# A change to a kernel

A Trainium2 kernel in Tile. Each change is traced through the code before it is run; then its result is given, and at the end why.

## The inputs

From the reference program:

~~~python
D_MODEL = 2048
BATCH = 1
SEQ = 256
DEPTH = 1
CHUNK = 64
Q_BLOCK = 128
EPS = 1e-6
MLA_HEADS = 8
MLA_Q_RANK = 512
MLA_KV_RANK = 512
MLA_NOPE = 128
MLA_ROPE = 64
MLA_V = 128
ROPE_THETA = 10000.0
MLA_WIDTH = MLA_HEADS * MLA_V
GLA_HEADS = 4
GLA_DK = 128
GLA_DV = 256
GLA_GATE_RANK = 16
GLA_GATE_NORMALIZER = 16.0
GLA_KEY = GLA_HEADS * GLA_DK
GLA_VAL = GLA_HEADS * GLA_DV
D_FF = 5632
N_MOD = 9
IN_SPLITS = (MLA_Q_RANK, MLA_KV_RANK, MLA_ROPE,
             GLA_KEY, GLA_KEY, GLA_VAL,
             GLA_GATE_RANK, GLA_VAL,
             D_MODEL, D_MODEL)
D_IN = sum(IN_SPLITS)
kernel_name = 'hybrid_mla_gla_macaron_adaln'
~~~

The reference program's inputs, by name, type and shape:

~~~text
x: float32 [1, 256, 2048]
c: float32 [1, 2048]
positions: int32 [1, 256]
w_ada: float32 [1, 2048, 18432]
b_ada: float32 [1, 18432]
g_ffn1: float32 [1, 2048]
w1_a: float32 [1, 2048, 5632]
w3_a: float32 [1, 2048, 5632]
w2_a: float32 [1, 5632, 2048]
g_mix: float32 [1, 2048]
w_in: float32 [1, 2048, 8272]
g_q_lat: float32 [1, 512]
w_uq: float32 [1, 512, 1536]
g_qn: float32 [1, 128]
g_qr: float32 [1, 64]
g_kv_lat: float32 [1, 512]
w_ukv: float32 [1, 512, 2048]
g_kn: float32 [1, 128]
g_kr: float32 [1, 64]
w_gk_up: float32 [1, 16, 512]
b_gk: float32 [1, 512]
g_gla: float32 [1, 256]
w_proj_a: float32 [1, 1024, 2048]
w_proj_b: float32 [1, 1024, 2048]
w_out: float32 [1, 2048, 2048]
g_ffn2: float32 [1, 2048]
w1_b: float32 [1, 2048, 5632]
w3_b: float32 [1, 2048, 5632]
w2_b: float32 [1, 5632, 2048]
g_final: float32 [1, 2048]
~~~

## The kernel

This version passes the check below. Parts that the changes do not touch are left out, as marked.

~~~python
import math
from contextlib import ExitStack, nullcontext
import numpy as np
import concourse.bass as bass
import concourse.tile as tile
from concourse import mybir
from concourse._compat import with_exitstack
F32 = mybir.dt.float32
F32R = mybir.dt.float32r
I32 = mybir.dt.int32
AF = mybir.ActivationFunctionType
ALU = mybir.AluOpType
AX = mybir.AxisListType
PSUM = bass.MemoryType.PSUM
P = 128
D = 2048
S = 256
TB = 2
KT = D // P
DFF = 5632
NC_FF = DFF // 512
H = 8
EPS = 1e-6
NEG = -3.0e38
MAGIC = 1.5 * 2.0 ** 23
INV2PI = [float.fromhex(v) for v in
# ... lines 27 to 32 stand in the diff
    PE, ACT, DVE, POOL, SP = nc.tensor, nc.scalar, nc.vector, nc.gpsimd, nc.sync
    const = ctx.enter_context(tc.tile_pool(name="const", bufs=1))
    wk = ctx.enter_context(tc.tile_pool(name="wk", bufs=2, reuse_waits="tile"))
    raws = ctx.enter_context(tc.tile_pool(name="raws", bufs=3, reuse_waits="tile"))
    hl = ctx.enter_context(tc.tile_pool(name="hl", bufs=6, reuse_waits="tile"))
    hTp = ctx.enter_context(tc.tile_pool(name="hTp", bufs=1, reuse_waits="tile"))
    psA = ctx.enter_context(tc.tile_pool(name="psA", bufs=2, space=PSUM, reuse_waits="tile"))
    psB = ctx.enter_context(tc.tile_pool(name="psB", bufs=4, space=PSUM, reuse_waits="tile"))
    def bank(name):
        return psB.tile([P, 512], F32, tag="bank", name=name)
    def acc_tile(name):
        return psA.tile([P, TB, 512], F32, tag="acc", name=name)
    def wkA(name):
        return wk.tile([P, 1024], F32, tag="wA", name=name)
# ... lines 47 to 55 stand in the diff
    rows = const.tile([P, 160], F32, name="rows")
    posi = const.tile([P, TB], I32, name="posi")
    ab = [const.tile([P, 2 * KT], F32, name=f"ab{i}") for i in range(3)]
    def rstd_of(dst, ss, n, width):
        t = wk.tile([P, 16], F32, tag="st", name="var", bufs=4)
        DVE.tensor_scalar(t[:, :width], ss, scalar1=1.0 / n, scalar2=EPS, op0=ALU.mult, op1=ALU.add)
        POOL.tensor_tensor(dst, t[:, :width], mhalf[:, :width], op=ALU.pow)
    def load_unit(ap, width=2048, pool=None):
        raw = pool() if pool else raws.tile([P, 2048], F32, tag="raw", name="raw")
        SP.dma_start(raw[:, :width], ap)
        return raw
    last_cast = [None]
    def split_raw(raw, src_cols, n):
        res = []
        per = max(1, (src_cols // n) // 2)
        k = 0
        while k * n < src_cols:
            w = min(per * n, src_cols - k * n)
            wh = hl.tile([P, 1024], F32R, tag="wh", name="wh")
            wl = hl.tile([P, 1024], F32R, tag="wl", name="wl")
            src = raw[:, k * n:k * n + w]
            last_cast[0] = ACT.copy(wh[:, :w], src)
            DVE.tensor_tensor(wl[:, :w], src, wh[:, :w].bitcast(F32), op=ALU.subtract)
            for q in range(w // n):
                res.append((wh[:, q * n:(q + 1) * n], wl[:, q * n:(q + 1) * n]))
            k += w // n
        return res
    def unit_parts(ap, nkt, n):
        return split_raw(load_unit(ap, nkt * n), nkt * n, n)
    def mm3(out, xh, xl, wh, wl, start, stop):
        PE.matmul(out, xh, wh, start=start, stop=False)
        PE.matmul(out, xh, wl, start=False, stop=False)
        PE.matmul(out, xl, wh, start=False, stop=stop)
    rate = [0.0, 0.0]
    def gemm(acc, units, n=512, tbm=None, mid=None, hook=None):
        total = sum(u[1] for u in units)
        tbm = tbm or (0, 0)
        i = 0
        held = []
        def run(tb, parts, i, xs, k0):
            for j, (wh, wl) in enumerate(parts):
                xh, xl = xs(k0 + j, tb)
                out = acc[tb][:, :n] if isinstance(acc, list) else acc[:, tb, :n]
                mm3(out, xh, xl, wh, wl, start=(i + j == 0), stop=(i + j == total - 1))
        for ui, (ap, nkt, k0, xs) in enumerate(units):
            if hook and ui in hook:
                hook[ui]()
            parts = unit_parts(ap, nkt, n)
            if tbm[0] <= ui < tbm[1]:
                held.append((parts, i, xs, k0))
                run(0, *held[-1])
                if ui == tbm[1] - 1:
                    if mid:
                        mid()
                    for h in held:
                        run(1, *h)
            else:
                for j, part in enumerate(parts):
                    if hook and j > 0 and ui + j / nkt in hook:
                        hook[ui + j / nkt]()
                    for tb in range(TB):
                        run(tb, [part], i + j, xs, k0 + j)
            i += nkt
            rate[1] += rate[0]
            while rate[1] >= 1.0:
                fill(1)
                rate[1] -= 1.0
        if hook and len(units) in hook:
            hook[len(units)]()
    ada_q = []
    ada_done = set()
    def ada_unit(c_bc, j, kt, pool=None):
        ada_done.add((j, kt))
        raw = load_unit(a["w_ada"][j, kt], pool=pool)
        dst = mod[:, j * 16 + kt:j * 16 + kt + 1]
        DVE.scalar_tensor_tensor(out=raw, in0=raw, scalar=1.0, in1=c_bc, op0=ALU.mult,
                                 op1=ALU.mult, accum_out=dst)
    def fill(k):
        while k > 0 and ada_q:
            ada_q.pop(0)()
            k -= 1
    def need(j, kt):
        while (j, kt) not in ada_done:
            fill(1)
# ... lines 140 to 166 stand in the diff
        need(3 * i, hi - 1)
        need(3 * i + 1, hi - 1)
        t = wk.tile([P, 16], F32, tag="st", name="modt", bufs=4)
        w = hi - lo
        DVE.tensor_tensor(ab[i][:, KT + lo:KT + hi], mod[:, sh + lo:sh + hi],
                          cols[:, C_BADA + sh + lo:C_BADA + sh + hi], op=ALU.add)
        DVE.tensor_tensor(t[:, :w], mod[:, sc + lo:sc + hi],
                          cols[:, C_BADA + sc + lo:C_BADA + sc + hi], op=ALU.add)
        DVE.scalar_tensor_tensor(out=ab[i][:, lo:hi], in0=t[:, :w], scalar=1.0,
                                 in1=cols[:, c_g + lo:c_g + hi], op0=ALU.add, op1=ALU.mult)
    def gate_rows(pool, i, scale, name):
        j = 3 * i + 2
        g = pool.tile([P, D], F32, tag="ring", name=name)
        have = set()
        def cols_of(kg):
            if kg not in have:
                have.add(kg)
                need(j, kg * 4 + 3)
                col = wk.tile([P, 16], F32, tag="st", name="gcol", bufs=4)
                k0 = j * 16 + kg * 4
                DVE.tensor_tensor(col[:, 0:4], mod[:, k0:k0 + 4],
                                  cols[:, C_BADA + k0:C_BADA + k0 + 4], op=ALU.add)
                if scale != 1.0:
                    DVE.tensor_scalar(col[:, 0:4], col[:, 0:4], scalar1=scale, scalar2=None, op0=ALU.mult)
                ps = bank("gate_ps")
                PE.transpose(ps[:4, :P], col[:, 0:4], ident)
                row = wk.tile([4, P], F32, tag="grow", name="gate_row", bufs=1)
                ACT.copy(row, ps[:4, :P])
                dst = a["scratch"][i, kg * 512:(kg + 1) * 512]
                POOL.dma_start(dst.rearrange("(k n) -> k n", k=4), row)
                POOL.dma_start(g[:, kg * 512:(kg + 1) * 512],
                               dst.rearrange("(o n) -> o n", o=1).to_broadcast([P, 512]))
            return g[:, kg * 512:(kg + 1) * 512]
        return cols_of
    ss_t = const.tile([P, TB, 4], F32, name="ss_t")
    rs_t = const.tile([P, TB], F32, name="rs_t")
    def sumsq_chunk(tb, n, eng=ACT):
        j = wkA("junk")
        xv, acc = x_sb[:, tb, n * 512:(n + 1) * 512], ss_t[:, tb, n:n + 1]
        if eng is ACT:
            ACT.activation(j[:, :512], xv, AF.Square, accum_out=acc)
        else:
            DVE.scalar_tensor_tensor(out=j[:, :512], in0=xv, scalar=1.0, in1=xv, op0=ALU.mult,
                                     op1=ALU.mult, accum_out=acc)
    def finish_rstd(tb):
        t = wk.tile([P, 16], F32, tag="st", name="ssum", bufs=4)
        DVE.tensor_reduce(t[:, 0:1], ss_t[:, tb, 0:3], axis=AX.X, op=ALU.add)
        DVE.tensor_scalar(t[:, 1:2], t[:, 0:1], scalar1=1.0 / D, scalar2=EPS, op0=ALU.mult, op1=ALU.add)
        DVE.tensor_scalar(t[:, 2:3], ss_t[:, tb, 3:4], scalar1=1.0 / D, scalar2=t[:, 1:2],
                          op0=ALU.mult, op1=ALU.add)
        POOL.tensor_tensor(rs_t[:, tb:tb + 1], t[:, 2:3], mhalf[:, 0:1], op=ALU.pow)
    def new_hT_tb(tb):
        return (hTp.tile([P, KT, P], F32R, tag=f"hTh{tb}", name="hTh"),
                hTp.tile([P, KT, P], F32R, tag=f"hTl{tb}", name="hTl"))
    def next_hT(i):
        hT = []
        def then(tb):
            hT.append(new_hT_tb(tb))
            for kg in range(4):
                with tc.high_priority() if kg == 0 else nullcontext():
                    norm_T(hT, i, tb, kg * 4, 4)
        return hT, then
    def new_hT():
        return [new_hT_tb(tb) for tb in range(TB)]
    def xs_of(hT):
# ... lines 232 to 244 stand in the diff
        hf = wkB("hf")
        for k in range(nk):
            kt = k0 + k
            o, s_ = hf[:, k * P:(k + 1) * P], ps[:, k * P:(k + 1) * P]
            if k % 2 == 0 and not early:
                DVE.tensor_scalar(o, s_, scalar1=ab[i][:, kt:kt + 1],
                                  scalar2=ab[i][:, KT + kt:KT + kt + 1], op0=ALU.mult, op1=ALU.add)
            else:
                ACT.activation(o, s_, AF.Identity, scale=ab[i][:, kt:kt + 1],
                               bias=ab[i][:, KT + kt:KT + kt + 1])
        hi = hT[tb][0][:, k0:k0 + nk, :]
        lo = hT[tb][1][:, k0:k0 + nk, :]
        hv = hf[:, :w].rearrange("p (k t) -> p k t", k=nk)
        ACT.copy(hi, hv)
        DVE.tensor_tensor(lo, hv, hi.bitcast(F32), op=ALU.subtract)
    def ffn_act(acc1, acc3):
        s = wkA("silu")
        sv = s.rearrange("p (t n) -> p t n", t=TB)
        ACT.activation(sv, acc1, AF.Silu)
        g = wkB("gact")
        DVE.tensor_tensor(g.rearrange("p (t n) -> p t n", t=TB), acc3, sv, op=ALU.mult)
        return g
    def ffn_gT(g, ring, name):
        gT = ring.tile([P, 2, 4, S], F32R, tag="ring", name=name)
        for kk in range(2):
            ps = bank("gT_ps")
            for k in range(2):
                for tb in range(TB):
                    c0 = tb * 512 + (kk * 2 + k) * P
                    PE.transpose(ps[:, k * S + tb * P:k * S + (tb + 1) * P], g[:, c0:c0 + P], ident)
            pv = ps.rearrange("p (k t) -> p k t", k=2)
            hi = gT[:, 0, kk * 2:kk * 2 + 2, :]
            ACT.copy(hi, pv)
            DVE.tensor_tensor(gT[:, 1, kk * 2:kk * 2 + 2, :], pv, hi.bitcast(F32), op=ALU.subtract)
        return gT
    def resid(acc, g, n, tbs, tail=False, then=None):
        with tc.high_priority() if tail and n == 3 else nullcontext():
            resid_ops(acc, g, n, tbs, tail)
# ... lines 283 to 285 left out
    def resid_ops(acc, g, n, tbs, tail):
        nt = len(tbs)
        t = wkA("res")
        tv = t[:, :nt * 512].rearrange("p (t n) -> p t n", t=nt)
        av = acc[tbs[0]].unsqueeze(1) if nt == 1 else acc
        DVE.tensor_tensor(tv, av, g(n).unsqueeze(1).broadcast_to([P, nt, 512]), op=ALU.mult)
        xv = x_sb[:, tbs[0]:tbs[0] + nt, n * 512:(n + 1) * 512]
        DVE.tensor_tensor(xv, xv, tv, op=ALU.add)
        for tb in tbs if tail else ():
            sumsq_chunk(tb, n)
            if n == 3:
                finish_rstd(tb)
    def add_product(units, g, n, tail, then, tbm, hook=None):
        g(n)
        if tail and n == 3:
            y = [bank("y0"), bank("y1")]
            gemm(y, units, tbm=tbm, mid=lambda: resid(y, g, n, [0], True, then))
            resid(y, g, n, [1], True, then)
        else:
            y = acc_tile("y")
            gemm(y, units, hook=hook)
            resid(y, g, n, [0, 1], tail)
    def ffn_down(w2, chunks, gTs, flush, g, tail, after=None, then=None):
        def xs_g(i):
            return lambda k, tb: (gTs[i][:, 0, k, tb * P:(tb + 1) * P],
                                  gTs[i][:, 1, k, tb * P:(tb + 1) * P])
        for n in range(4):
            add_product([(w2[c, n], 4, 0, xs_g(i)) for i, c in enumerate(chunks)], g, n, tail, then,
                        (len(chunks) - 3, len(chunks)), hook={2: flush} if n == 0 else None)
            if after:
                after(n)
    def up_units(w, c, xs):
        return [(w[kg, c], 4, kg * 4, xs) for kg in range(4)]
    def ffn_up(w1, w3, chunks, ring, xs, first=False):
        gTs, late = [], []
        def flush():
            while late:
                gTs.append(ffn_gT(late.pop(0), ring, "gT"))
        for c in chunks:
            a1 = acc_tile("a1")
            gemm(a1, up_units(w1, c, xs), tbm=(0, 3) if first and c == chunks[0] else None)
            flush()
            a3 = acc_tile("a3")
# ... lines 329 to 527 stand in the diff
            ACT.dma_start(rows[:, 0:128], a["rows"][:, 0:128].to_broadcast([P, 128]))
            ACT.dma_start(rows[:, 128:160], a["freq"].to_broadcast([P, 32]))
        rate[0] = RATE
        g_row = gate_rows(f1r, 0, 0.5, "ga1")
        ffn_down(a["w2_a"], list(range(NPRO)), gTs, lambda: gTs.append(ffn_gT(g_of.pop(NPRO - 1), f1r, "gT")), g_row, False)
        chunks = range(NPRO, NC_FF)
        gTs, flush = ffn_up(a["w1_a"], a["w3_a"], chunks, f1r, xs)
        mod_cols(1, 0, 16, C_GMX)
        hT, then = next_hT(1)
        ffn_down(a["w2_a"], list(chunks), gTs, flush, g_row, True, after=lambda n: fill(1000 if n == 2 else 0),
                 then=then)
        rate[0] = 0.0
    xs = xs_of(hT)
    def parts_T(dst_hi, dst_lo, src):
        ACT.copy(dst_hi, src)
        DVE.tensor_tensor(dst_lo, src, dst_hi.bitcast(F32), op=ALU.subtract)
    def v3(t, n=512):
        return t.rearrange("p (t n) -> p t n", t=TB)[:, :, :n]
    win = a["w_in"]
    def in_units(i):
        return [(win[kg, i], 4, kg * 4, xs) for kg in range(4)]
    I_KV, I_GA, I_GO, I_H, I_GB = 0, 1, 5, 7, 11
    with tc.tile_pool(name="mx", bufs=1, reuse_waits="tile") as mx:
# ... lines 551 to 553 left out
        with tc.tile_pool(name="mla", bufs=1, reuse_waits="tile") as ml:
            posf = ml.tile([P, TB], F32, name="posf")
            DVE.tensor_copy(posf, posi)
            scr = wkA("scr")
            part = lambda i: scr[:, i * 64:(i + 1) * 64]
            ang = part(0)
# ... lines 560 to 564 left out
            a2 = part(1)
            DVE.tensor_tensor(a2, ang, a1r.bitcast(F32), op=ALU.subtract)
            turn, tx, tr = part(2), part(3), part(4)
            def frac(dst, src):
                DVE.tensor_scalar(tr, src, scalar1=MAGIC, scalar2=None, op0=ALU.add)
                DVE.tensor_scalar(tr, tr, scalar1=-MAGIC, scalar2=None, op0=ALU.add)
                DVE.tensor_tensor(dst, src, tr, op=ALU.subtract)
# ... lines 572 to 574 left out
            for i, (src, j) in enumerate(terms):
# ... lines 576 to 580 left out
                else:
                    DVE.tensor_tensor(turn, turn, tx, op=ALU.add)
            frac(turn, turn)
            tbv = lambda t: t.rearrange("p (t f) -> p t f", t=TB)
            sn, cs, nsn = tbv(part(5)), tbv(part(6)), tbv(part(7))
            def sin_of(dst):
# ... lines 587 to 589 left out
                ACT.activation(dst.rearrange("p t f -> p (t f)"), tx, AF.Sin)
            sin_of(sn)
            DVE.tensor_scalar(turn, turn, scalar1=0.25, scalar2=None, op0=ALU.add)
# ... lines 593 to 595 left out
            scale = 192.0 ** -0.5
            gq = part(8)
            DVE.tensor_scalar(gq, rows[:, 0:64], scalar1=scale, scalar2=None, op0=ALU.mult)
            tabs = []
            for g in (gq, rows[:, 64:128]):
# ... lines 601 to 608 left out
                tabs.append((ta, tb_))
            gqk = ml.tile([P, 1], F32, name="gqk")
            DVE.scalar_tensor_tensor(out=gqk, in0=cols[:, C_GQN:C_GQN + 1], scalar=scale,
                                     in1=cols[:, C_GKN:C_GKN + 1], op0=ALU.mult, op1=ALU.mult)
            def latent(parts, c_g, name):
                junk = wkA("junk")
                ss = wk.tile([P, 16], F32, tag="st", name="lss", bufs=4)
                rs = ml.tile([P, TB], F32, tag="lrs", name="lrs", bufs=2)
# ... lines 617 to 629 left out
                def finish():
                    for kk in range(2):
# ... lines 632 to 638 left out
                        for k in range(2):
                            kt = kk * 2 + k
# ... lines 641 to 646 left out
            acc = acc_tile("lat")
# ... lines 648 to 650 left out
            for u in range(8):
                if u == 2:
                    kv_done()
                for j, (wh, wl) in enumerate(unit_parts(a["w_qc"][u], 2, 592)):
                    k = u * 2 + j
                    for tb in range(TB):
                        xh, xl = xs(k, tb)
# ... lines 658 to 672 left out
            kss = wk.tile([P, 16], F32, tag="st", name="kss", bufs=4)
# ... lines 674 to 694 left out
            def gate_a(n, hook):
                acc = acc_tile("ga")
# ... lines 697 to 699 left out
            def mla_pair(hp, k_hook):
# ... lines 701 to 708 left out
                kss = wk.tile([P, 16], F32, tag="st", name="kss", bufs=4)
                DVE.tensor_reduce(kss[:, 0:4], sk[:, :512].rearrange("p (g d) -> p g d", g=4),
                                  axis=AX.X, op=ALU.add)
# ... lines 712 to 721 left out
                st = {}
                def queries(hook):
# ... lines 724 to 728 left out
                    qss = wk.tile([P, 16], F32, tag="st", name="qss", bufs=4)
                    for tb in range(TB):
                        DVE.tensor_reduce(qss[:, tb * 2:tb * 2 + 2],
                                          sqv[:, tb, 0:256].rearrange("p (h d) -> p h d", h=2),
                                          axis=AX.X, op=ALU.add)
                        DVE.tensor_reduce(qss[:, 4 + tb * 2:6 + tb * 2],
                                          sqv[:, tb, 256:384].rearrange("p (h d) -> p h d", h=2),
                                          axis=AX.X, op=ALU.add)
# ... lines 737 to 757 left out
                def keys_T():
                    st["k"] = ml.tile([P, 2, S], F32, tag="kT", name="kT")
                    ACT.copy(flat(st["k"]), tr("kT_ps", kn, P))
                def queries_T():
                    st["q"] = ml.tile([P, 2, S], F32, tag="qT", name="qT")
# ... lines 763 to 776 left out
                        mxs = wk.tile([P, 16], F32, tag="st", name="mxs", bufs=4)
# ... lines 778 to 808 left out
            for hp in range(1, 4):
                parts = mla_pair(hp, {0: probs_T, 1: outputs})
# ... lines 811 to 816 left out
        for n in range(4):
            acc = acc_tile("pa")
# ... lines 819 to 822 left out
        with tc.tile_pool(name="late", bufs=1, reuse_waits="tile") as lt, ExitStack() as ctx2:
            c_bc = load_c(lt)
# ... lines 825 to 828 left out
            with tc.tile_pool(name="gla", bufs=1, reuse_waits="tile") as gl:
# ... lines 830 to 864 left out
                def gla_head(h, hook):
# ... lines 866 to 891 left out
                    st = gl.tile([P, 3, 256], F32, tag="st3", name="st3")
# ... lines 893 to 928 left out
                        gss = wk.tile([P, 16], F32, tag="st", name="gss", bufs=4)
# ... lines 930 to 956 left out
                def gate_b(n, hook=None):
                    acc = acc_tile("gb")
# ... lines 959 to 962 left out
                def proj_b(n, sb):
                    acc = acc_tile("pb")
# ... lines 965 to 974 left out
            mT = new_hT()
            def merge_T(kg):
                for tb in range(TB):
                    ps = bank("mT_ps")
                    for k in range(4):
                        PE.transpose(ps[:, k * P:(k + 1) * P],
                                     m_sb[:, tb, (kg * 4 + k) * P:(kg * 4 + k + 1) * P], ident)
                    parts_T(mT[tb][0][:, kg * 4:kg * 4 + 4, :], mT[tb][1][:, kg * 4:kg * 4 + 4, :],
# ... lines 983 to 988 left out
            lt2 = ctx2.enter_context(tc.tile_pool(name="late2", bufs=1, reuse_waits="tile"))
            g_row = gate_rows(lt2, 1, 1.0, "ga2")
            hT, then = next_hT(2)
            for n in range(4):
                if n == 3:
                    fill(1000)
                    mod_cols(2, 0, 16, C_GF2)
                add_product([(a["w_out"][kg, n], 4, kg * 4, xs_of(mT)) for kg in range(4)],
                            g_row, n, True, then, (1, 4), hook={1: lambda: merge_T(3)} if n == 0 else None)
            rate[0] = 0.0
    with tc.tile_pool(name="f2", bufs=1, reuse_waits="tile") as f2, \
            tc.tile_pool(name="f2r", bufs=7, reuse_waits="tile") as f2r:
        xs = xs_of(hT)
        c_bc = load_c(f2)
        q_ada(c_bc, 8)
        rate[0], rate[1] = 0.5, -4.0
        gTs, flush = ffn_up(a["w1_b"], a["w3_b"], range(6), f2r, xs, True)
        fill(1000)
        g_row = gate_rows(f2r, 2, 0.5, "ga3")
        ffn_down(a["w2_b"], list(range(6)), gTs, flush, g_row, False)
        chunks = range(6, NC_FF)
        gTs, flush = ffn_up(a["w1_b"], a["w3_b"], chunks, f2r, xs)
        gfin = f2.tile([P, D], F32, tag="cbc", name="gfin")
        ACT.dma_start(gfin, a["g_final"].to_broadcast([P, D]))
        def scale_g(n):
            if n < 3:
                for tb in range(TB):
                    xv = x_sb[:, tb, n * 512:(n + 1) * 512]
                    DVE.tensor_tensor(xv, xv, gfin[:, n * 512:(n + 1) * 512], op=ALU.mult)
        def finish(tb):
            r = rs_t[:, tb:tb + 1]
            part = lambda n: x_sb[:, tb, n * 512:(n + 1) * 512]
            DVE.scalar_tensor_tensor(out=part(3), in0=part(3), scalar=r, in1=gfin[:, 1536:2048],
                                     op0=ALU.mult, op1=ALU.mult)
            SP.dma_start(a["out"][tb, :, 1536:2048], part(3))
            ACT.mul(part(0), part(0), r)
            ACT.dma_start(a["out"][tb, :, 0:512], part(0))
            DVE.tensor_scalar(part(2), part(2), scalar1=r, scalar2=None, op0=ALU.mult)
            SP.dma_start(a["out"][tb, :, 1024:1536], part(2))
            ACT.mul(part(1), part(1), r)
            ACT.dma_start(a["out"][tb, :, 512:1024], part(1))
        ffn_down(a["w2_b"], list(chunks), gTs, flush, g_row, True, after=scale_g, then=finish)
def _units(w):
    K, N = w.shape
    return np.ascontiguousarray(
        w.reshape(K // 512, 4, 128, N // 512, 512).transpose(0, 3, 2, 1, 4)
    ).reshape(K // 512, N // 512, 128, 2048)
def _cols(v):
    return v.reshape(-1, 128).T
def _layout(i):
    f = {k: np.asarray(v) for k, v in i.items()}
    r = {"x": f["x"].reshape(TB, P, D), "c": f["c"].reshape(1, D)}
    r["pos"] = f["positions"].reshape(TB, P).T
    r["w_ada"] = f["w_ada"][0].T.reshape(9, KT, P, D)
    cols = np.concatenate([_cols(f[k][0]) for k in (
        "b_ada", "g_ffn1", "g_mix", "g_ffn2", "g_q_lat", "g_kv_lat", "g_qn", "g_kn")], axis=1)
    r["rows"] = np.concatenate([f[k][0] for k in ("g_qr", "g_kr", "g_gla")]).reshape(1, 384)
    r["g_final"] = f["g_final"].reshape(1, D)
    for k in ("w1_a", "w3_a", "w2_a", "w1_b", "w3_b", "w2_b", "w_proj_a", "w_proj_b", "w_out"):
        r[k] = _units(f[k][0])
    w = f["w_in"][0]
    q, kv, kr, gq, gk, gv, glr, go, ga, gb = np.split(
        w, np.cumsum([512, 512, 64, 512, 512, 1024, 16, 1024, 2048]), axis=1)
    heads = [p for h in range(4) for p in (gq[:, h * 128:(h + 1) * 128], gk[:, h * 128:(h + 1) * 128],
                                           gv[:, h * 256:(h + 1) * 256])]
    r["w_in"] = _units(np.concatenate([kv, ga, go] + heads + [gb], axis=1))
    qc = np.concatenate([q[:, :256], kr, q[:, 256:], glr], axis=1)
    r["w_qc"] = qc.reshape(8, 2, P, 592).transpose(0, 2, 1, 3).reshape(8, P, 1184)
    u = f["w_uq"][0].reshape(4, P, 4, 2, 192)
    u = np.concatenate([u[..., :128].reshape(4, P, 4, 256), u[..., 128:].reshape(4, P, 4, 128)], axis=-1)
    r["w_uq"] = u.transpose(2, 1, 0, 3).reshape(4, P, 4 * 384)
    r["w_ukv"] = f["w_ukv"][0].reshape(4, P, 4, 512).transpose(2, 1, 0, 3).reshape(4, P, 2048)
    r["w_gk"] = np.concatenate([f["w_gk_up"][0], f["b_gk"].reshape(1, 512)], axis=0)
    t = np.arange(P)
    same = (t[:, None] // 64) == (t[None, :] // 64)
# ... lines 1064 to 1071 stand in the diff
    import concourse.bacc as bacc
    from concourse.bass_utils import run_bass_kernel_spmd
    arrays = _layout(inputs)
    nc = bacc.Bacc("TRN2", target_bir_lowering=False, num_devices=1)
    aps = {k: nc.dram_tensor(f"in_{k}", v.shape, mybir.dt.from_np(v.dtype), kind="ExternalInput").ap()
           for k, v in arrays.items()}
    aps["out"] = nc.dram_tensor("out", (TB, P, D), F32, kind="ExternalOutput").ap()
    aps["scratch"] = nc.dram_tensor("scratch", (3, D), F32).ap()
    with tile.TileContext(nc) as tc:
        layer_kernel(tc, aps)
    r = run_bass_kernel_spmd(nc, [{f"in_{k}": v for k, v in arrays.items()}], core_ids=[0])
    return r.results[0]["out"].reshape(1, S, D)
~~~

## The check

Each version is built for the chip and then run in the instruction-level simulator with its race detector on. The run must end, and the outputs must be finite and agree with the reference within bounds. A version can fail by a data race, a semaphore race, a deadlock, NaN or inf, wrong values, a read of memory that it has not written, or a refusal by the build. The simulator fills memory that was never written with NaN and refuses most reads of bytes that still belong to an earlier tile. Tile gives a tile its slot at its first write; tiles of one tag take their slots in the order in which the code first writes them, while other ready work may be reordered; a deadlock over slots is found when the kernel is built.

## Change 1, to the kernel above

~~~diff
--- before.py
+++ after.py
@@ -27,6 +27,21 @@
           ("0x1.46p-3", "-0x1.9f2p-16", "-0x1.1b2p-30", "0x1.106p-44", "-0x1.6bp-57")]
 C_BADA, C_GF1, C_GMX, C_GF2, C_GQL, C_GKV, C_GQN, C_GKN = 0, 144, 160, 176, 192, 196, 200, 201
 R_GQR, R_GKR, R_GGLA, R_FREQ = 0, 64, 128, 384
+NPRO = 6
+GROUPS = (1, 5, 10)
+STARTS = [sum(GROUPS[:g]) for g in range(len(GROUPS))]
+EVERY = [(c, wi) for c in range(NPRO) for wi in range(2)]
+FRONT = [[], EVERY[-4:], EVERY[:4]]
+def opening_order():
+    slots = []
+    for gi, (k0, nk) in enumerate(zip(STARTS, GROUPS)):
+        by_row = nk - 2 if gi == len(GROUPS) - 1 else nk
+        last = FRONT[gi + 1] if gi + 1 < len(GROUPS) else []
+        slots += [(gi, *e, k0 + k) for k in range(by_row) for e in FRONT[gi]]
+        slots += [(gi, *e, k0 + k) for e in FRONT[gi] for k in range(by_row, nk)]
+        slots += [(gi, *e, k0 + k) for e in EVERY if e not in FRONT[gi] + last for k in range(nk)]
+        slots += [(gi, *e, k0 + k) for e in last for k in range(nk)]
+    return [slots[q:q + 4] for q in range(0, len(slots), 4)]
 @with_exitstack
 def layer_kernel(ctx: ExitStack, tc: tile.TileContext, a: dict):
     nc = tc.nc
@@ -47,9 +62,9 @@
     def wkB(name):
         return wk.tile([P, 1024], F32, tag="wB", name=name)
     x_sb = const.tile([P, TB, D], F32, name="x_sb")
-    small = const.tile([P, 588], F32, name="small")
-    cols, ident, tri, strict, ind = (small[:, 0:202], small[:, 202:330], small[:, 330:458],
-                                     small[:, 458:586], small[:, 586:588])
+    small = const.tile([P, 604], F32, name="small")
+    cT, ident, cols, tri, strict, ind = (small[:, 0:16], small[:, 16:144], small[:, 144:346], small[:, 346:474],
+                                         small[:, 474:602], small[:, 602:604])
     mhalf = const.tile([P, 16], F32, name="mhalf")
     POOL.memset(mhalf, -0.5)
     mod = const.tile([P, 144], F32, name="mod")
@@ -140,27 +155,32 @@
     def q_ada(c_bc, j):
         for kt in range(KT):
             ada_q.append(lambda kt=kt: ada_unit(c_bc, j, kt))
-    WARM = 16
     warm = []
+    pacc = []
+    def keep_warm(n):
+        for _ in range(n):
+            tc.keep_in_program_order(PE.matmul(warm[0], warm[1], warm[1], start=True, stop=True))
     def load_c(pool, first=False):
         c_bc = pool.tile([P, D], F32, tag="cbc", name="c_bc")
         if not first:
             ACT.dma_start(c_bc, a["c"].to_broadcast([P, D]))
             ACT.activation(c_bc, c_bc, AF.Silu)
             return c_bc
-        SP.dma_start(c_bc[0:1, :], a["c"])
+        SP.dma_start(small[:, 0:144], a["small"][:, 0:144])
         ones = wkA("ones")[:, :P]
         POOL.memset(ones, 1.0)
+        warm.extend([pacc[0][:, 0, 0:P], ones])
         ACT.activation(mod[:, 0:16], mhalf, AF.Silu)
-        ACT.activation(c_bc[0:1, :], c_bc[0:1, :], AF.Silu)
+        sT = wk.tile([P, 16], F32, tag="st", name="silu_c", bufs=4)
+        ACT.activation(sT, cT, AF.Silu)
+        keep_warm(6)
         for kg in range(4):
             ps = bank("c_ps")
-            PE.matmul(ps, ones[0:1, :], c_bc[0:1, kg * 512:(kg + 1) * 512], start=True, stop=True)
+            for k in range(4):
+                tc.keep_in_program_order(
+                    PE.transpose(ps[:, k * P:(k + 1) * P], sT[:, kg * 4 + k:kg * 4 + k + 1].broadcast_to([P, P]), ident))
             ACT.copy(c_bc[:, kg * 512:(kg + 1) * 512], ps)
-        ps = bank("warm")
-        for _ in range(WARM):
-            PE.matmul(ps[:, 0:P], ones, ones, start=True, stop=True)
-        warm.extend([ps, ones])
+        keep_warm(12)
         return c_bc
     def mod_cols(i, lo, hi, c_g):
         sh, sc = 3 * i * 16, (3 * i + 1) * 16
@@ -232,13 +252,16 @@
         return lambda k, tb: (hT[tb][0][:, k, :], hT[tb][1][:, k, :])
     def norm_T(hT, i, tb, k0, nk):
         mod_T(hT, i, tb, k0, nk, xn_T(tb, k0, nk))
-    def xn_T(tb, k0, nk):
+    last_xn = [None]
+    def xn_T(tb, k0, nk, in_order=False):
         w = nk * P
         xn = wkA("xn")
-        ACT.mul(xn[:, :w], x_sb[:, tb, k0 * P:k0 * P + w], rs_t[:, tb:tb + 1])
+        last_xn[0] = ACT.mul(xn[:, :w], x_sb[:, tb, k0 * P:k0 * P + w], rs_t[:, tb:tb + 1])
         ps = bank("xT")
         for k in range(nk):
-            PE.transpose(ps[:, k * P:(k + 1) * P], xn[:, k * P:(k + 1) * P], ident)
+            t = PE.transpose(ps[:, k * P:(k + 1) * P], xn[:, k * P:(k + 1) * P], ident)
+            if in_order:
+                tc.keep_in_program_order(t)
         return ps
     def mod_T(hT, i, tb, k0, nk, ps, early=False):
         w = nk * P
@@ -329,199 +352,179 @@
             gemm(a3, up_units(w3, c, xs))
             late.append(ffn_act(a1, a3))
         return gTs, flush
-    NPRO = 6
-    GROUPS = (3, 6, 7)
-    FRONT = ((0, 0), (0, 1), (1, 0))
     ADA_END = 5
     RATE = 0.75
     with tc.tile_pool(name="f1", bufs=1, reuse_waits="tile") as f1, \
             tc.tile_pool(name="f1r", bufs=7, reuse_waits="tile") as f1r:
+        raws_of = opening_order()
+        last_group = len(GROUPS) - 1
+        late, gTs, todo, g_of, silu_of, sums = [], [], [], {}, {}, {}
+        n_raw = [0]
+        def ramp_raw():
+            n_raw[0] += 1
+            n = n_raw[0]
+            ring = (n % 5 in (2, 4) if n < 10 else n % 4 == 0) and not late and not gTs
+            return (f1r.tile([P, 2048], F32, tag="ring", name="raw") if ring else
+                    raws.tile([P, 2048], F32, tag="raw", name="raw"))
+        pacc.extend([acc_tile("pacc"), acc_tile("pacc")])
         c_bc = load_c(f1, True)
-        for tb in range(TB):
-            for hf in range(2):
-                SP.dma_start(x_sb[:, tb, hf * 1024:(hf + 1) * 1024],
-                             a["x"][tb, :, hf * 1024:(hf + 1) * 1024])
-        SP.dma_start(small, a["small"])
-        for tb in range(TB):
-            for n in range(4):
-                sumsq_chunk(tb, n, DVE)
-            finish_rstd(tb)
-        hT = new_hT()
-        xs = xs_of(hT)
-        sums = []
-        gTs = []
-        starts = [sum(GROUPS[:g]) for g in range(len(GROUPS))]
-        raws_of, first_use = [], {}
-        for gi, nk in enumerate(GROUPS):
-            cw = [(c, wi) for c in range(NPRO) for wi in range(2) if (c, wi) not in FRONT]
-            step = 1 if gi == 0 else 2
-            slots = [(gi, c, wi, k) for q in range(0, nk, step) for c, wi in FRONT
-                     for k in range(q, min(q + step, nk))]
-            slots += [(gi, c, wi, k) for c, wi in cw for k in range(nk)]
-            per = len(FRONT) if gi == 0 else 4
-            head = len(FRONT) * nk
-            groups = [slots[q:min(q + per, head)] for q in range(0, head, per)]
-            groups += [slots[q:q + 4] for q in range(head, len(slots), 4)]
-            for grp in groups:
-                for _, c, wi, k in grp:
-                    first_use.setdefault(starts[gi] + k, len(raws_of))
-                raws_of.append(grp)
-        before = [sum(len(g) for g in raws_of[:r]) for r in range(len(raws_of) + 1)]
         for kt in range(KT):
             for j in (1, 0):
-                ada_q.append(lambda kt=kt, j=j: ada_unit(
-                    c_bc, j, kt, lambda: ramp_raw(f1r if kt < GROUPS[0] else None)))
+                ada_q.append(lambda kt=kt, j=j: ada_unit(c_bc, j, kt, ramp_raw))
         n_ada = len(ada_q)
         for j in (2, 3, 4, 5):
             q_ada(c_bc, j)
         n_all = len(ada_q)
-        marks = [(before[first_use[k]], 2 * (k + 1)) for k in range(GROUPS[0])]
-        for gi in range(1, len(GROUPS)):
-            k = starts[gi] + GROUPS[gi] - 1
-            marks.append((before[first_use[k]], 2 * (k + 1)))
-        marks.append((before[-1], n_ada + ADA_END))
+        fill(1)
+        for tb in range(TB):
+            SP.dma_start(x_sb[:, tb, :], a["x"][tb])
+        fill(1)
+        SP.dma_start(small[:, 144:604], a["small"][:, 144:604])
+        hT = new_hT()
+        xs = xs_of(hT)
+        early = (2, 3, 5, 6, 7, 9, 10, 12)
+        marks = [(len(early) - 1, early[-1]), (26, n_ada), (len(raws_of), n_ada + ADA_END)]
         def target(r):
-            b = before[r]
-            for (b0, n0), (b1, n1) in zip(marks, marks[1:]):
-                if b <= b1:
-                    return n0 + (n1 - n0) * (b - b0) / max(1, b1 - b0)
-            return marks[-1][1]
-        xnT = {}
-        blocks = []
-        for k0, nk in zip(starts, GROUPS):
-            blocks += [(k0, nk)] if nk <= 4 else [(k0 + q, min(2, nk - q)) for q in range(0, nk, 2)]
-        edges = [k0 + nk for k0, nk in blocks]
-        cast = [None]
-        hfs = {}
-        def issue_xT(upto):
-            while blocks and blocks[0][0] <= upto:
-                k0, nk = blocks.pop(0)
-                with tc.issue_after(cast[0].ins) if cast[0] else nullcontext():
-                    ps = [xn_T(tb, k0, nk) for tb in range(TB)]
-                for k in range(nk):
-                    xnT[k0 + k] = [p[:, k * P:(k + 1) * P] for p in ps]
-        lows = []
-        hdone = [0]
+            if r < len(early):
+                return early[r]
+            for (r0, n0), (r1, n1) in zip(marks, marks[1:]):
+                if r <= r1:
+                    return n0 + (n1 - n0) * (r - r0) // (r1 - r0)
+        xnT, hfs, lows = {}, {}, []
+        h_rows = [(k, 1) for k in range(6)] + [(k, 2) for k in range(6, KT, 2)]
+        def x_block(tb, k0):
+            ps = xn_T(tb, k0, 4, True)
+            for k in range(4):
+                xnT[k0 + k, tb] = ps[:, k * P:(k + 1) * P]
+            return ps
+        def keep_x(tb, k0, ps):
+            ACT.copy(x_sb[:, tb, k0 * P:(k0 + 4) * P], ps)
+            for k in range(4):
+                xnT.pop((k0 + k, tb))
         def h_tiles():
-            while True:
-                k0 = hdone[0]
-                n = 1 if k0 < GROUPS[0] else next((b1 - k0 for b1 in edges if b1 > k0), 1)
-                if k0 >= KT or any((j, k) not in ada_done for j in range(2) for k in range(k0, k0 + n)):
+            while h_rows:
+                k0, n = h_rows[0]
+                if any((j, k) not in ada_done for j in range(2) for k in range(k0, k0 + n)):
                     return
-                hdone[0] += n
+                h_rows.pop(0)
                 mod_cols(0, k0, k0 + n, C_GF1)
-                issue_xT(k0)
                 hf = wkB("hf")[:, :TB * n * P].rearrange("p (t k n) -> p t k n", t=TB, k=n)
-                for tb in range(TB):
-                    for k in range(n):
-                        ACT.activation(hf[:, tb, k], xnT[k0 + k][tb], AF.Identity,
-                                       scale=ab[0][:, k0 + k:k0 + k + 1],
-                                       bias=ab[0][:, KT + k0 + k:KT + k0 + k + 1])
+                for k in range(n):
+                    scale, bias = ab[0][:, k0 + k:k0 + k + 1], ab[0][:, KT + k0 + k:KT + k0 + k + 1]
+                    if (k0 + k, 0) in xnT:
+                        for tb in range(TB):
+                            with tc.issue_after(last_xn[0].ins):
+                                ACT.activation(hf[:, tb, k], xnT[k0 + k, tb], AF.Identity, scale=scale, bias=bias)
+                    else:
+                        ACT.activation(hf[:, :, k], x_sb[:, :, (k0 + k) * P:(k0 + k + 1) * P], AF.Identity,
+                                       scale=scale, bias=bias)
+                hfs[k0] = hf
+                if k0 < GROUPS[0]:
+                    continue
+                for tb in range(TB):
                     ACT.copy(hT[tb][0][:, k0:k0 + n, :], hf[:, tb])
                 lows.append((k0, n, hf))
-                hfs[k0] = hf
         def low_tiles():
             while lows:
                 k0, n, hf = lows.pop(0)
                 for tb in range(TB):
                     DVE.tensor_tensor(hT[tb][1][:, k0:k0 + n, :], hf[:, tb],
                                       hT[tb][0][:, k0:k0 + n, :].bitcast(F32), op=ALU.subtract)
-        parts = {}
-        late = []
-        front = {}
-        n_raw = [0]
-        issue_xT(0)
-        for _ in range(WARM // 2):
-            tc.keep_in_program_order(PE.matmul(warm[0][:, 0:P], warm[1], warm[1], start=True, stop=True))
-        def ramp_raw(pool):
-            if pool is None:
-                n_raw[0] += 1
-                pool = f1r if n_raw[0] % 4 == 0 and not late and not gTs else raws
-            return (f1r.tile([P, 2048], F32, tag="ring", name="raw") if pool is f1r else
-                    raws.tile([P, 2048], F32, tag="raw", name="raw"))
-        def evacuate(r, gi, c, wi, acc):
-            if gi == 0 and wi == 0:
-                sums.append(f1r.tile([P, 2, TB, 512], F32, tag="ring", name=f"sum{c}"))
-            if gi == 0:
-                if isinstance(acc, list):
-                    for tb in range(TB):
-                        ACT.copy(sums[c][:, wi, tb], acc[tb])
+        def pieces(e):
+            acc = pacc[slot_of[e]]
+            if isinstance(acc, list):
+                return [(acc[tb].unsqueeze(1), slice(tb, tb + 1)) for tb in range(TB)]
+            return [(acc, slice(0, TB))]
+        def add_up(e):
+            c, wi = e
+            if c not in sums:
+                sums[c] = [f1r.tile([P, 2, TB, 512], F32, tag="ring", name=f"sum{c}"), set()]
+            dst, have = sums[c]
+            for p, ts in pieces(e):
+                if wi in have:
+                    DVE.tensor_tensor(dst[:, wi, ts], p, dst[:, wi, ts], op=ALU.add)
                 else:
-                    ACT.copy(sums[c][:, wi], acc)
+                    ACT.copy(dst[:, wi, ts], p)
+            have.add(wi)
+        def silu(c):
+            silu_of[c] = wkA("silu")
+            ACT.activation(silu_of[c], sums[c][0][:, 0].rearrange("p t n -> p (t n)"), AF.Silu)
+        def glu(c):
+            g_of[c] = wkB("gact")
+            DVE.tensor_tensor(g_of[c], sums[c][0][:, 1].rearrange("p t n -> p (t n)"), silu_of.pop(c), op=ALU.mult)
+        def finished(r, gi, e):
+            if gi < last_group and e in FRONT[gi + 1] and e in FRONT_OPEN:
                 return
-            if isinstance(acc, list):
-                for tb in range(TB):
-                    DVE.tensor_tensor(sums[c][:, wi, tb], acc[tb], sums[c][:, wi, tb], op=ALU.add)
-            else:
-                DVE.tensor_tensor(sums[c][:, wi], acc, sums[c][:, wi], op=ALU.add)
-            if gi == len(GROUPS) - 1:
-                todo.append((r + 1, lambda: silu(c) if wi == 0 else glu(c)))
-                if wi == 1:
+            add_up(e)
+            free_slots.append(slot_of.pop(e))
+            if gi == last_group:
+                c, wi = e
+                todo.append((r + 1, lambda: glu(c) if wi else silu(c)))
+                if wi:
                     late.append(c)
                     if c < NPRO - 1:
                         todo.append((r + 3, lambda: gTs.append(ffn_gT(g_of.pop(c), f1r, "gT"))))
-        todo = []
-        g_of = {}
-        def silu(c):
-            front["pre", c] = wkA("silu")
-            ACT.activation(front["pre", c], sums[c][:, 0].rearrange("p t n -> p (t n)"), AF.Silu)
-        def glu(c):
-            g_of[c] = wkB("gact")
-            DVE.tensor_tensor(g_of[c], sums[c][:, 1].rearrange("p t n -> p (t n)"), front.pop(("pre", c)),
-                              op=ALU.mult)
         def do_todo(upto):
             with tc.issue_after(last_cast[0].ins):
                 for t in [t for t in todo if t[0] <= upto]:
                     todo.remove(t)
                     t[1]()
-        def product(acc, gi, c, wi, k):
+        def product(r, gi, e, k, weights):
+            first = e not in slot_of
+            if first:
+                slot_of[e] = free_slots.pop(0)
+            acc = pacc[slot_of[e]]
+            last = k == STARTS[gi] + GROUPS[gi] - 1
+            stop = last and not (gi < last_group and e in FRONT[gi + 1] and e in FRONT_OPEN)
             for tb in range(TB):
-                xh, xl = xs(starts[gi] + k, tb)
                 out = acc[tb] if isinstance(acc, list) else acc[:, tb, :]
-                if gi == 0 and (c, wi) in FRONT:
-                    PE.matmul(out, hfs[k][:, tb, 0], parts[gi, c, wi, k], start=(k == 0), stop=(k == GROUPS[0] - 1))
-                    continue
-                mm3(out, xh, xl, *parts[gi, c, wi, k], start=(k == 0), stop=(k == GROUPS[gi] - 1))
+                if gi == 0:
+                    PE.matmul(out, hfs[k][:, tb, 0], weights, start=first, stop=stop)
+                else:
+                    mm3(out, *xs(k, tb), *weights, start=first, stop=stop)
+            if last:
+                finished(r, gi, e)
+        FRONT_OPEN = FRONT[1][1:] + FRONT[2]
+        for tb in range(TB):
+            for n in range(4):
+                sumsq_chunk(tb, n, DVE if n % 2 else ACT)
+            finish_rstd(tb)
+            x_ps = x_block(tb, 0)
+            keep_warm(9)
+            if tb == 0:
+                held = x_ps
+        x_blocks = [lambda: keep_x(0, 0, held), lambda: keep_x(1, 0, x_ps)]
+        x_blocks += [lambda tb=tb, k0=k0: keep_x(tb, k0, x_block(tb, k0)) for k0 in (4, 8, 12) for tb in range(TB)]
+        pacc.append([bank("pacc0"), bank("pacc1")])
+        slot_of, free_slots = {}, [0, 1, 2]
+        x_again = [lambda tb=tb: SP.dma_start(x_sb[:, tb, :], a["x"][tb]) for tb in range(TB)]
         for r, grp in enumerate(raws_of):
             fill(int(target(r)) - (n_all - len(ada_q)))
-            if r < GROUPS[0]:
+            if r == 0:
                 h_tiles()
-                low_tiles()
-            raw = ramp_raw(None if r >= GROUPS[0] else raws)
-            b0 = 0
-            while b0 < len(grp):
-                b1 = b0 + 1
-                while b1 < len(grp) and grp[b1][:3] == grp[b0][:3]:
-                    b1 += 1
-                gi, c, wi, k = grp[b0]
-                while b0 < b1:
-                    kt = starts[gi] + grp[b0][3]
-                    w = min(b1 - b0, 4 - kt % 4)
-                    SP.dma_start(raw[:, b0 * 512:(b0 + w) * 512],
-                                 a[("w1_a", "w3_a")[wi]][kt // 4, c][:, (kt % 4) * 512:(kt % 4 + w) * 512])
-                    b0 += w
-            if r < GROUPS[0]:
-                for q, sl in enumerate(grp):
-                    parts[sl] = raw[:, q * 512:(q + 1) * 512]
+            raw = ramp_raw()
+            SP.dma_start(raw, a["w_open"][r])
+            if grp[0][0] == 0:
+                weights = [raw[:, q * 512:(q + 1) * 512] for q in range(4)]
             else:
-                for sl, part in zip(grp, split_raw(raw, len(grp) * 512, 512)):
-                    parts[sl] = part
-                cast[0] = last_cast[0]
+                if grp[0][0] == 1 and len(pacc) < 4:
+                    pacc.append([bank("pacc2"), bank("pacc3")])
+                    free_slots.insert(0, 3)
+                weights = split_raw(raw, 2048, 512)
                 do_todo(r)
             low_tiles()
             h_tiles()
-            if any(k0 <= starts[gi] + k for k0, n, _ in lows for gi, c, wi, k in grp):
+            assert not h_rows or all(k < h_rows[0][0] for _, _, _, k in grp), (r, grp, h_rows)
+            if any(k0 <= k < k0 + n for k0, n, _ in lows for _, _, _, k in grp):
                 low_tiles()
-            if r + 1 < len(raws_of) and r >= GROUPS[0]:
-                issue_xT(int(target(r + 1)) // 2)
-            for gi, c, wi, k in grp:
-                if k == 0:
-                    front[c, wi] = (acc_tile("pacc") if (c, wi) != FRONT[-1] else
-                                    [bank("pacc0"), bank("pacc1")])
-                acc = front[c, wi]
-                product(acc, gi, c, wi, k)
-                if k == GROUPS[gi] - 1:
-                    evacuate(r, gi, c, wi, front.pop((c, wi)))
+            for q, ((gi, c, wi, k), w) in enumerate(zip(grp, weights)):
+                product(r, gi, (c, wi), k, w)
+                if gi == 0 and x_blocks and q < 3:
+                    x_blocks.pop(0)()
+            if not h_rows and x_again:
+                x_again.pop(0)()
+            if grp[-1][0] == last_group and (c, wi) not in FRONT[-1] and 3 in free_slots:
+                free_slots.remove(3)
         do_todo(len(raws_of) + 3)
         with tc.issue_after(last_cast[0].ins):
             ACT.dma_start(posi, a["pos"])
@@ -1064,8 +1067,11 @@
     tri = same & (t[:, None] <= t[None, :])
     strict = same & (t[:, None] > t[None, :])
     ind = (t[:, None] // 64) == np.arange(2)[None, :]
-    consts = np.concatenate([np.eye(P), tri, strict, ind], axis=1).astype(np.float32)
-    r["small"] = np.concatenate([cols, consts], axis=1)
+    consts = np.concatenate([tri, strict, ind], axis=1).astype(np.float32)
+    r["small"] = np.concatenate([f["c"].reshape(KT, P).T, np.eye(P, dtype=np.float32), cols, consts], axis=1)
+    r["w_open"] = np.stack([
+        np.concatenate([f[("w1_a", "w3_a")[wi]][0][k * P:(k + 1) * P, c * 512:(c + 1) * 512]
+                        for _, c, wi, k in slots], axis=1) for slots in opening_order()])
     r["freq"] = (10000.0 ** (-np.arange(0, 64, 2, dtype=np.float64) / 64)).astype(np.float32).reshape(1, 32)
     return {k: np.ascontiguousarray(v) for k, v in r.items()}
 def kernel(**inputs):
~~~

### Trace

1. The hunks in diff order.
- Module level: `NPRO`, `GROUPS = (1, 5, 10)`, `STARTS`, `EVERY`, `FRONT` and `opening_order()` fix the order of the opening weights.
- `small` grows from 588 to 604 columns, with `cT` and `ident` first.
- `load_c`: silu(c) is broadcast by PE transposes, and `keep_warm` writes `pacc[0]` from `ones` (tag wA).
- `xn_T`: records `last_xn` and has an optional program order.
- Opening of f1: PSUM accumulators `pacc` (two psA tiles, then psB banks), `h_rows`, x kept transposed in `x_sb`, `sums`, `todo`, and x reloaded.
- `_layout`: new column order in `small`, new `w_open`.

2. `opening_order()` by hand.
- STARTS = 0, 1, 6.
- Group 0 has 8 + 4 = 12 slots, r 0 to 2.
- Group 1 has 20 + 20 + 20 = 60, r 3 to 17.
- Group 2 has 32 + 8 + 80 = 120, r 18 to 47.
- All lengths divide by 4, so each `raw` is a full 2048 columns. `_layout` iterates the same lists, so data and order agree.

3. `small`: 16 + 128 + 202 + 128 + 128 + 2 = 604, and the concatenation has the same order. The first DMA writes 0:144 (`cT`, `ident`), the second 144:604, before `mod_cols` reads `cols`. The growth is 64 bytes per partition. Closed.

4. Does the transpose broadcast c? The output is in.T @ identity. With `in[k, m] = s[k]` for every m, out[m, n] = s[n]. Column kg*4+k of `cT` holds c[(kg*4+k)*128 + n], which lands at kg*512 + k*128 + n. The values are right. The step-0 operand stays within partition rows, and dim 0 still steps the partitions, as the Trainium skill (SBUF page) requires.

5. Does `ones` starve tag wA (2 slots)? It lives until the second `keep_warm(9)`. Junk and xn tiles use the other slot one at a time, and each is finished by work that precedes the next. No cycle appears. The warm matmuls write `pacc[0]` before r 0, where the first product has `start=first` = True. The Trainium skill (PSUM page) says such a matmul clears the bits and overwrites. Closed.

6. Accumulator slots.
- r0: (0,0), (0,1), (1,0), (1,1) take slots 0, 1, 2, 0, each closed and evacuated.
- r2: (4,0) closes in slot 2. Then (4,1), (5,0), (5,1) stay open in 0, 1, 2.
- r3: slot 3 is inserted and (4,0) takes it with start True. The other three continue with start False. Each has its own banks, so no start clears another group's bits.
- r7: `add_up` adds (4,0) onto the sum that group 0 copied and copies the other three as their first value. `have` gives this choice correctly.

7. Bank slots (4). xT tb0 and tb1 are released by `keep_x` at r0 q=0 and q=1. `pacc0/1` are first written at q=2. The remaining six x blocks run at r0 q=2, r1 q=0..2, r2 q=0..1, all before `pacc2/3` at r3.
- Does `gT_ps` deadlock? (0,1) finishes at r26, so gT0 is traced at r29, while slot 3 is used by (2,0) until r30. The transposes wait for `pacc2/3`, but the r29 and r30 products depend on none of their results, `issue_after` ties only the todo work to an earlier cast, and other ready work may pass. At r30 slot 3 is free and removed, so `gT_ps` gets a bank. No cycle.

8. Does the assert on `h_rows` hold?
- Targets: r3 6 units, head 3, k=1. r4 7, head 3, k=2. r5 9, head 4, k=3. r6 10, head 5, k=4. r7 12, head 6, k=5.
- r18: 12 + 220//19 = 23, head 10, k=6. r22: 27, head 12, k=10. r25: 30, head 14, k=13. r26: 32, list empty.
- It holds throughout.

9. Is the x overwrite safe? `keep_x` replaces 512 columns after their own transposes. `h_tiles` for k=1 runs at r2, after both k0=0 blocks were kept at r0. The reloads in `x_again` fire at r26 and r27, both before `resid`. Tile orders them after the reads. Closed.

10. Who writes each row of `hT`? The lines in `h_tiles` are:
`hfs[k0] = hf`
`if k0 < GROUPS[0]: continue`
`ACT.copy(hT[tb][0][:, k0:k0 + n, :], hf[:, tb])`
`lows.append((k0, n, hf))`
- For the first entry (0, 1), 0 < 1 holds, so the high copy and the append are skipped. `low_tiles` therefore never writes row 0 of the low half either.
- Entries (1,1) to (14,2) write rows 1 to 15.
- The removed code copied and appended for every row, its first group included.

11. Is row 0 read? Within the opening, group 0 reads `hfs[0]`, and groups 1 and 2 call `xs(k, tb)` for k = 1 to 15, so it is not read there. After the opening, `ffn_up(a["w1_a"], a["w3_a"], chunks, f1r, xs)` runs for chunks 6 to 10. `up_units` gives `(w[0, c], 4, 0, xs)`, and `run` calls `xs(k0 + j, tb)` with k = 0.
- `mm3` then reads `hT[0][0][:, 0, :]` and `hT[0][1][:, 0, :]`, and the same for tb 1.

12. Could another line fill it? `xs` comes from `hT = new_hT()` in the opening, and `hT` is first rebound by `next_hT(1)`, after that `ffn_up`. `mod_T` is not called on this `hT`. The lines from the opening's end to that call are all printed, and none writes row 0. `hTp` has fresh tags whose first tiles these are, so the bytes have no earlier writer and hold the fill value.

13. Weighing. The certain fault, on every schedule, is the read of `hT` row 0, in both halves and both token blocks, by the first matmuls of chunk 6. Those bytes were never written. The simulator fills them with NaN, so a report as NaN is the nearby alternative, but the cause met first is the unwritten read. The bank wait of step 7 is only a possible fault and closes. The forecast is a read of memory that was never written.

Verdict before the run: it reads memory that it has not written, or goes out of bounds (chance of passing: 4 in 100).

### Result

The version read memory that it had not written, or went out of bounds.

~~~text
RuntimeError: Attempt to read data for sbuf tensor hTh_154 (id: 22) accessed memory that's uninitialized
~~~

## Trying a fix

Steps 10 to 12 found this fault. The message's `hTh_154` is a high half of the opening's `hT`, whose row 0 `continue` leaves unwritten until chunk 6 reads it. Removing the skip at its source also queues the matching low half through `lows`.

~~~diff
--- before.py
+++ after.py
@@ -420,6 +420,4 @@
                                        scale=scale, bias=bias)
                 hfs[k0] = hf
-                if k0 < GROUPS[0]:
-                    continue
                 for tb in range(TB):
                     ACT.copy(hT[tb][0][:, k0:k0 + n, :], hf[:, tb])
~~~

Row 0 now gets its high copy at r 0 and its low subtraction in the `low_tiles()` that follows, for both token blocks. Its `hf` slot in tag wB must already serve group 0 through r 2, and the third `hf`, row 2's, comes only at r 3, after every reader. No tile is added. Group 0 still reads `hfs[0]`. What remains is a race or a wrong value later on that the stopped run hid. Chance of passing: 90 in 100.

The patched version passed the check.

The pass confirms that skipping row 0 was the fault. It does not show how a chip behaves, where the patched version was not run. The patch cures it: both halves of row 0 are now written, and no other row was skipped. It gives up keeping those two copies and two subtractions out of r 0. They could instead be issued at r 3, before row 2 takes its `hf` slot.

## Why change 1 failed

The rule is that a matmul may not read SBUF which no instruction has written; it comes from the check and the message. Before the change, `h_tiles` ran the high copy and `lows.append` for every row, first group included, which protected the later read. A chip would be harmed too (not run): by the code, leftover bytes would enter every sum of chunks 6 to 10.

The trace in hindsight. The forecast was right. Step 10 decided it, by running the entry `(0, 1)` through the `continue`; step 11 supplied the reader after the opening, and step 12 excluded another writer. The slot counts of 12, 60 and 120 and the targets 23, 27, 30 and 32 at r18, r22, r25 and r26 recount correctly. The result settles step 13's choice between NaN and an unwritten read. The bank question that step 7 closed concerns lines that the patched version keeps unchanged, and that version builds and passes, so it is no deadlock.

To carry over. When a change lets the first phase read a source tile directly and skips writing the shared operand for those rows, list every later reader of that operand, outside the rewritten block as well, and find who writes each row before it.
